# A change to a kernel

A Trainium2 kernel in raw Bass. Each change is traced through the code before it is run; then its result is given, and at the end why.

## The inputs

From the reference program:

~~~python
D_MODEL = 2048
BATCH = 1
SEQ = 256
DEPTH = 2
N_MIXERS = 2
N_HEADS = 16
HEAD_DIM = D_MODEL // N_HEADS
D_FF = 4 * D_MODEL
CONV_WIDTH = 3
Q_BLOCK = 128
N_ATTN_LAYERS = (DEPTH + 1) // 2
N_CONV_LAYERS = DEPTH // 2
N_MOD = 6
DEEPNORM_ALPHA = (2.0 * DEPTH) ** 0.25
DEEPNORM_BETA = (8.0 * DEPTH) ** -0.25
LN_EPS = 1e-5
MOD_INIT_SCALE = 0.1
kernel_name = "hybrid_stickbreak_shortconv_deepnorm_adaln"
_drawn_inputs = setup_inputs
def setup_inputs(seed: int = 0) -> dict:
    key = jax.random.key(seed)
    ks = jax.random.split(key, 20)
    d, f = D_MODEL, D_FF
    nrm = jax.random.normal
    x = nrm(ks[0], (BATCH, SEQ, d), jnp.float32)
    c = nrm(ks[1], (BATCH, d), jnp.float32)
    mod_w = nrm(ks[2], (DEPTH, d, N_MOD * d), jnp.float32) * (d ** -0.5) * MOD_INIT_SCALE
    mod_b = nrm(ks[3], (DEPTH, N_MOD * d), jnp.float32) * 0.01
    ln_g = 1.0 + 0.02 * nrm(ks[4], (DEPTH, 2, d), jnp.float32)
    ln_b = 0.02 * nrm(ks[5], (DEPTH, 2, d), jnp.float32)
    v_col_scale = jnp.concatenate([jnp.ones((2 * d,), jnp.float32),
                                   jnp.full((d,), DEEPNORM_BETA, jnp.float32)])
    attn_w_qkv = nrm(ks[6], (N_ATTN_LAYERS, d, 3 * d), jnp.float32) * (d ** -0.5) * v_col_scale
    attn_w_o = nrm(ks[7], (N_ATTN_LAYERS, d, d), jnp.float32) * (d ** -0.5) * DEEPNORM_BETA
    conv_w_in = nrm(ks[8], (N_CONV_LAYERS, d, 3 * d), jnp.float32) * (d ** -0.5)
    conv_w = nrm(ks[9], (N_CONV_LAYERS, CONV_WIDTH, d), jnp.float32) * (CONV_WIDTH ** -0.5)
    conv_b = nrm(ks[10], (N_CONV_LAYERS, d), jnp.float32) * 0.01
    conv_w_out = nrm(ks[11], (N_CONV_LAYERS, d, d), jnp.float32) * (d ** -0.5) * DEEPNORM_BETA
    mlp_w1 = nrm(ks[12], (DEPTH, d, f), jnp.float32) * (d ** -0.5) * DEEPNORM_BETA
    mlp_b1 = nrm(ks[13], (DEPTH, f), jnp.float32) * 0.01
    mlp_w2 = nrm(ks[14], (DEPTH, f, d), jnp.float32) * (f ** -0.5) * DEEPNORM_BETA
    mlp_b2 = nrm(ks[15], (DEPTH, d), jnp.float32) * 0.01
    return {"x": x, "c": c, "mod_w": mod_w, "mod_b": mod_b, "ln_g": ln_g, "ln_b": ln_b,
            "attn_w_qkv": attn_w_qkv, "attn_w_o": attn_w_o,
            "conv_w_in": conv_w_in, "conv_w": conv_w, "conv_b": conv_b, "conv_w_out": conv_w_out,
            "mlp_w1": mlp_w1, "mlp_b1": mlp_b1, "mlp_w2": mlp_w2, "mlp_b2": mlp_b2}
def setup_inputs(seed=0):
    import zlib
    import numpy as np
    out = dict(_drawn_inputs(seed))
    spreads = {}
    factors = {'mod_b': 5.646, 'conv_b': 8.0, 'mlp_b1': 8.0, 'mlp_b2': 5.372}
    for name, (base, spread) in spreads.items():
        noise = np.random.default_rng([zlib.crc32(name.encode()), seed]).standard_normal(out[name].shape)
        drawn = base * np.exp(spread * noise) if base else spread * noise
        out[name] = __import__('jax').numpy.asarray(drawn.astype(out[name].dtype))
    for name, factor in factors.items():
        out[name] = (out[name] * factor).astype(out[name].dtype)
    return out
~~~

## The kernel

This version passes the check below. Parts that the changes do not touch are left out, as marked.

~~~python
from contextlib import ExitStack
import numpy as np
import concourse.bass as bass
from concourse import mybir
F32 = mybir.dt.float32
F32R = mybir.dt.float32r
ALU = mybir.AluOpType
ACT = mybir.ActivationFunctionType
P = 128
CREDIT_RAW = 8
CREDIT_SPLIT = 4
CREDIT_BANKS = 2
# ... lines 13 to 15 left out
def build_trunk(nc, x, c, mod_w, mod_b, ln_g, ln_b, attn_w_qkv, attn_w_o,
                conv_w_in, conv_w, conv_b, conv_w_out, mlp_w1, mlp_b1, mlp_w2, mlp_b2, out):
    _, T, D = x.shape
    DEPTH = mod_w.shape[0]
    FF = mlp_w1.shape[2]
    KT = D // P
    TT = T // P
    HEADS = KT
    GC = 512
    GT = GC // P
    NCH = 8
    CK = KT // NCH
    NG = D // GC
    FC = FF // D
    SLOTS = 4
# ... lines 31 to 37 left out
    W_O = 3 * NG
    W_MLP = [W_O + NG, 0]
# ... lines 40 to 43 left out
    W_TAIL = [W_O, W_CIN - NG, W_COUT, W_END - NG]
    N_CHUNKS = W_END * NCH
    S_CONV = NG * FC
    S_MLP = [0, S_CONV + 2 * NG]
    U_MLP = [0, NG * FC + 3 * NG]
    U_CIN = NG * FC
    TURN_AFTER = 0
# ... lines 51 to 59 left out
    N_VISITS = len(VISITS)
    QC = QKV * PART_CH
    BANK0 = N_VISITS - W_O
# ... lines 63 to 89 left out
    def reduced(b):
        return sum(not is_gate(i) for i in range(2, b + 1))
    def mods_written(b):
        return 2 * STARTS + sum(not is_gate(i) for i in range(STARTS, b + 1))
    def chained(i):
        if i < START_TILES:
            return i // PAIRS * PART_OPS + 2 * (i % PAIRS + 1)
        return 2 * PART_OPS + i - START_TILES + 1
    def tile_loaded(i):
        return 16 * sum(2 if s < START_TILES else 1 for s in range(i % RING, i + 1, RING))
    def block_chained(b):
        return PART_OPS * (b + 1) if b < 2 else chained(KT * b - 1)
    AHEAD = 4
    N_O, N_HEADS, N_MLP0 = W_O * NCH, W_O * NCH + SLOTS, W_MLP[0] * NCH
# ... lines 104 to 114 stand in the diff
        return PAIRS + (n - 1) * PAIRS // (LEADING - 1)
# ... lines 116 to 122 stand in the diff
    def h_highs(n, t, q):
        return n * TT * NG + H_HIGH_ORDER.index((t, q)) + 1
    def h_lows(n, t, q):
        return n * TT * NG + H_LOW_ORDER.index((t, q)) + 1
    TILES_OF = [tiles_early(n) for n in range(N_MLP0)]
    done = TILES_FIRST + N_HEAD_TILES + sum(TILES_OF)
    for n0, n1, unit in ((N_MLP0 + 8, W_TAIL[1] * NCH + 20, UNITS + SHIFT_F),
                         (W_CIN * NCH + 8, W_COUT * NCH + 20, UNITS + SCALE_F),
                         (W_MLP[1] * NCH + 12, W_MLP[1] * NCH + 160, UNITS + GATE_F)):
        first, last, free = done, block_of(unit) * KT, 0
        TILES_OF += [0] * (n0 - len(TILES_OF))
        while done < last:
            n, now = len(TILES_OF), 0
            wanted = first + (n - n0 + 1) * (last - first) / (n1 - n0)
            while n >= free and done + now < min(wanted, last) and now < 2:
                now += 1
                if (done + now) % KT == 0:
                    b = (done + now) // KT
                    late = 3 if is_gate(b) else 0
                    SUMS_AFTER[n + late], WRITE_AFTER[n + late + 4], free = b, b, n + late + 4
# ... lines 143 to 145 left out
    GATE_AT = {n: b for n, b in SUMS_AFTER.items() if is_gate(b)}
    TILE_AT = [TILES_FIRST]
    for n in range(N_CHUNKS):
        TILE_AT.append(TILE_AT[-1] + TILES_OF[n] + (N_HEAD_TILES if n == N_HEADS - 1 else 0))
# ... lines 150 to 157 left out
    with ctx:
# ... lines 159 to 171 left out
        hid_high = sb("hid_high", [P, KT, T], F32R)
        hid_low = sb("hid_low", [P, KT, T], F32R)
        y = sb("y", [P, KT, T])
        res = sb("res", [P, TT, D])
        h_high = sb("h_high", [P, KT, T], F32R)
        h_low = sb("h_low", [P, KT, T], F32R)
# ... lines 178 to 194 left out
        vec = sb("vec", [P, V_ALL])
        mod = sb("mod", [P, DEPTH * MODT])
        cond = sb("cond", [P, 2, KT])
        coef = sb("coef", [P, LNS - 1, 3, KT])
        coef0 = sb("coef0", [P, KT])
        ident = sb("ident", [P, P])
        ones = sb("ones", [P, P], F32R)
        neg_ones = sb("neg_ones", [P, P])
        neg_tri = sb("neg_tri", [P, P])
        stats = sb("stats", [P, TT, NG, 6])
        sums = sb("sums", [P, WT])
        moments = sb("moments", [P, TT, 2])
        roots = sb("roots", [P, TT, 3])
# ... lines 208 to 219 stand in the diff
        def x_in_ps(k):
            return bank[5 + k % GT // 2][:, T * (k % 2):T * (k % 2 + 1)]
        def h0_pieces(b):
            if b == 0:
                return [(slice(k, k + 1), stage[:, 0, k:k + 1]) for k in range(GT // 2)]
            return [(start_tiles(b), stage[:, 0, GT // 2:GT] if b == 1 else stage[:, (b - 1) % 2])]
        H0_PIECES = [sum(len(h0_pieces(i)) for i in range(b + 1)) for b in range(STARTS)]
        LEAD = 3
        STEPS = HEADS + 3
        c_in = sem("c_in")
        c_turned = sem("c_turned")
        small_in = sem("small_in")
        x_in = sem("x_in")
# ... lines 233 to 240 left out
        chunk_mult = sem("chunk_mult")
        banks_free = sem("banks_free")
# ... lines 243 to 254 left out
        mod_reduced = sem("mod_reduced")
# ... lines 256 to 268 left out
        att_hi, att_lo = sem("att_hi"), sem("att_lo")
# ... lines 270 to 317 left out
        def chunk_slots(n):
            if n // NCH == END and n % NCH < SLOTS:
                halves = [t[:, :, :].rearrange("p k t -> p (k t)").rearrange("p (s c n) -> p s c n", s=SLOTS, c=CK)
                          for t in (h_high, h_low)]
# ... lines 322 to 327 left out
        rows_loop = flat(stage[:, 0]).rearrange("p (t n) -> p t n", t=TT)
# ... lines 329 to 338 left out
        def _(sp_):
            mod_units = mod_rows[0].rearrange("p k (u n) -> p k u n", n=D)
            def weights(w):
                if w < W_MLP[0]:
                    return wo_rows, 0, (w - W_O) * GC
# ... lines 344 to 392 left out
            for n in range(FIRST_STEP, N_HEADS + AHEAD):
# ... lines 394 to 399 left out
            heads0 = TILE_AT[N_HEADS] - N_HEAD_TILES
            for i in range(AHEAD):
                load_chunk(N_HEADS + AHEAD + i)
                load_tiles(heads0 + i * N_HEAD_TILES // AHEAD, heads0 + (i + 1) * N_HEAD_TILES // AHEAD)
            load_tiles(TILE_AT[N_HEADS], TILE_AT[N_HEADS + AHEAD])
            for n in range(N_HEADS + 2 * AHEAD, N_CHUNKS):
# ... lines 406 to 414 left out
        def _(pool):
# ... lines 416 to 436 left out
            def step(ins):
                n_coef[0] += 1
                ins.then_inc(coefs, 1)
                pool.wait_ge(coefs, n_coef[0])
            def coefficients(n):
# ... lines 442 to 448 left out
                step(pool.tensor_scalar(k[:, SC1], mod[:, sc:sc + KT], 1.0, 1.0, ALU.add, ALU.mult))
                step(pool.tensor_tensor(k[:, A_], k[:, SC1], g, ALU.mult))
                step(pool.tensor_tensor(k[:, B_], k[:, SC1], b, ALU.mult))
                step(pool.tensor_tensor(k[:, B_], k[:, B_], mod[:, sh:sh + KT], ALU.add))
# ... lines 453 to 461 left out
        def _(act):
# ... lines 463 to 477 left out
            act.nop().then_inc(banks_free, CREDIT_BANKS)
# ... lines 479 to 481 left out
            act.activation(vec[:, 0:V_CW], bank[7][:, 0:V_CW], ACT.Copy).then_inc(turned_out, 1)
            act.activation(vec[:, V_CW:V_ALL], bank[6][:, 0:V_ALL - V_CW], ACT.Copy).then_inc(turned_out, 1)
# ... lines 484 to 498 left out
            def high(n):
                if n in GATE_AT:
                    b = GATE_AT[n]
                    act.wait_ge(mod_chain, block_chained(b))
                    if gates_split(b) > 1:
                        act.wait_ge(mod_sums, previous_gate(b) + 1)
                    act.activation(gate_high[:, :], mod_acc[:, b % 2, :], ACT.Copy).then_inc(gate_upper, 1)
                act.wait_ge(raw_in[n % NCH], n // NCH * 16 + 16)
                act.wait_ge(chunk_mult, free_after(n) + 1 + CREDIT_SPLIT)
                act.activation(chunk_slots(n)[0], raw[:, n % NCH], ACT.Copy).then_inc(high_done, 1)
            def highs(w, late=None, first=SLOTS):
                for j in range(first, NCH):
                    high(w * NCH + j)
                    if late and j == SLOTS:
                        late()
                for j in range(SLOTS):
                    high((w + 1) * NCH + j)
                act.wait_ge(chunk_mult, w * NCH + (CREDIT_SPLIT + NCH))
            def soft_log(s):
# ... lines 518 to 521 left out
                act.activation(e, z_ps[s % 4][:, 0:ZC], ACT.Abs).then_inc(att_act, 1)
# ... lines 523 to 533 left out
            def take_out(v):
                act.wait_ge(chunk_mult, LAST_CHUNK[v] + 1 + CREDIT_SPLIT)
# ... lines 536 to 539 left out
                ins.then_inc(parts_out if goes_on(v + 2) else banks_free, 1)
            def put_back(v):
# ... lines 542 to 544 left out
                ins.then_inc(banks_free, 1)
            def make_h0(b):
                act.wait_ge(cond_dve, b + 4)
                act.wait_ge(turned, 5 + max(b, 1))
                for ks, rows in h0_pieces(b):
# ... lines 550 to 553 left out
                    act.activation(h_high[:, ks, :], rows, ACT.Copy).then_inc(h0_high, 1)
            visit_at = {n + SLOTS: v for v, n in LAST_CHUNK.items()}
            high(0)
            make_h0(0)
            for n in range(1, N_O + SLOTS):
# ... lines 559 to 570 left out
                high(n)
# ... lines 572 to 575 left out
            def empty(par, dst):
                act.activation(dst(0), bank[2 * par][:, :], ACT.Copy)
                act.activation(dst(1), bank[2 * par + 1][:, :], ACT.Copy).then_inc(banks_free, 1)
            def copy_rows(par, dst):
                act.activation(dst[:, 0, :], bank[2 * par][:, :], ACT.Copy)
                act.activation(dst[:, 1, :], bank[2 * par + 1][:, :], ACT.Copy).then_inc(rows_done, 1)
            def output_high(o):
                act.wait_ge(att_o, o + 1)
                act.activation(h_high[:, o, :], o_ps[o % 2], ACT.Copy).then_inc(att_hi, 1)
            for s in range(2, HEADS + 2):
                if LEAD <= s < HEADS:
                    soft_log(s)
                a = s - 2
                act.wait_ge(att_cum, a + 1)
                if a >= 3:
                    act.wait_ge(att_o, a - 2)
# ... lines 592 to 597 stand in the diff
                i = (n * TT + t) * NG + q
                act.wait_ge(xn_turned, i + 1)
                if t:
                    act.wait_ge(h_done, h_lows(n, 0, q))
                elif n:
                    act.wait_ge(h_done, h_lows(n - 1, 1, q))
                for m in range(GT):
                    k = q * GT + m
                    ins = act.activation(turned_h(q)[:, m, :], x_ps[i % NG][:, m * P:(m + 1) * P], ACT.Identity,
                                         scale=coef[:, n, A_, k:k + 1], bias=coef[:, n, B_, k:k + 1])
                ins.then_inc(x_free, 1)
            def make_h_high(n, t, q):
                act.wait_ge(x_free, (n * TT + t) * NG + q + 1)
                act.activation(h_high[:, q * GT:(q + 1) * GT, toks(t)], turned_h(q), ACT.Copy).then_inc(h_high_done, 1)
            def make_both(n, t, q):
                make_h(n, t, q)
                make_h_high(n, t, q)
            def root(n, t):
                i = n * TT + t
                var, r = roots[:, t, 0:1], roots[:, t, 1:2]
                act.wait_ge(ln_chain, 5 * i + 2)
                act.activation(r, var, ACT.Ln).then_inc(root_act, 1)
                act.wait_ge(root_act, 2 * i + 1)
                act.activation(r, r, ACT.Exp, scale=-0.5).then_inc(root_act, 1)
# ... lines 622 to 628 stand in the diff
                for j in range(SLOTS, NCH):
                    high((w0 + NG - 1) * NCH + j)
                if n == LNS - 1:
                    root(n, 0)
                    root(n, 1)
                    return
                after = (w0 + NG) * NCH
                high(after)
                root(n, 0)
                for j in range(1, SLOTS):
                    high(after + j)
                act.wait_ge(coefs, COEF_DONE[n])
                make_both(n, 0, 0)
                make_both(n, 0, 1)
                make_h(n, 0, 2)
                root(n, 1)
                make_h_high(n, 0, 2)
                make_h(n, 0, 3)
                make_both(n, 1, 0)
                high(after + SLOTS)
                make_both(n, 1, 1)
                make_h_high(n, 0, 3)
                make_both(n, 1, 2)
                high(after + SLOTS + 1)
                make_both(n, 1, 3)
                high(after + SLOTS + 2)
                high(after + SLOTS + 3)
                load_rows(n, g_row, b_row)
            def hidden_group(layer, f, g, late):
                highs(f * (2 * NG) + g + W_MLP[layer], late, SLOTS if f or g else NCH)
                copy_rows(g % 2, rows_loop)
            def turned_hidden(layer, f, g):
# ... lines 661 to 664 left out
                for m in range(GT):
                    at = f * KT + g * GT + b1 + m
                    ins = act.activation(feat[:, m, :], bank[2 * (g % 2) + m // 2][:, T * (m % 2):T * (m % 2 + 1)],
                                         ACT.Relu, bias=vec[:, at:at + 1])
                ins.then_inc(banks_free, 1)
                act.wait_ge(banks_free, w + BANK0 + CREDIT_BANKS + 1)
# ... lines 671 to 674 left out
                act.activation(hid_high[:, g * GT:(g + 1) * GT, :], feat, ACT.Copy).then_inc(hidden_high, 1)
            def mlp(layer):
                for f in range(FC):
# ... lines 678 to 681 left out
                    if f < FC - 1:
                        for g in range(NG):
                            highs(f * (2 * NG) + g + W_MLP[layer] + NG,
                                  None if g else lambda: turned_hidden(layer, f, NG - 1))
                tail(2 * layer + 1, lambda: turned_hidden(layer, FC - 1, NG - 1))
            tail(0)
            mlp(0)
            def turned_conv(i):
                g, par = i % NG, i % 2
                act.wait_ge(rows_turned, U_CIN + i + 1)
# ... lines 692 to 696 left out
            for i in range(3 * NG):
                highs(W_CIN + i, (lambda: turned_conv(i - 1)) if i else None, SLOTS if i else NCH)
                copy_rows(i % 2, rows_loop)
                if i < NG:
                    load_later(1, i)
            tail(2, lambda: turned_conv(3 * NG - 1))
            mlp(1)
        @block.vector
        def _(dve):
# ... lines 706 to 714 left out
            def add_tiles(i0, i1):
                for i in range(i0, i1):
# ... lines 717 to 719 left out
                    if b == 0:
# ... lines 721 to 735 left out
                        continue
# ... lines 737 to 743 left out
            def write_block(b):
                dve.wait_ge(mod_sums, b + 1)
                if not is_gate(b) and b > 1:
                    for i, ps in enumerate(turned_sums(b)):
                        dve.tensor_reduce(sums[:, i * GT:(i + 1) * GT], ps[:, :].rearrange("p (m n) -> p m n", m=GT),
                                          mybir.AxisListType.X, ALU.add).then_inc(mod_reduced, 1)
                    dve.wait_ge(mod_reduced, 2 * reduced(b))
                if b < STARTS:
                    ks = start_tiles(b)
                    n = ks.stop - ks.start
                    dve.wait_ge(turned_out, 2)
                    for part, unit in ((0, SHIFT_M), (1, SCALE_M)):
                        t = unit * KT + ks.start
                        dve.tensor_tensor(mod[:, t:t + n], (sums if b > 1 else mod_ps)[:, n * part:n * (part + 1)],
                                          vec[:, V_MODB + t:V_MODB + t + n], ALU.add).then_inc(mod_done, 1)
                    dve.wait_ge(mod_done, 2 * (b + 1))
                    dve.tensor_scalar(coef0[:, ks], mod[:, t:t + n], 1.0, 1.0, ALU.add, ALU.mult
                                      ).then_inc(cond_dve, 1)
                    return
                unit, half = unit_of(b)
                if is_gate(b):
                    dve.wait_ge(gate_in, 16 * (GATES.index(unit) + 1))
                    for i in range(2):
                        row = gate_row[:, half * WIDE + i * GC:half * WIDE + (i + 1) * GC]
                        dve.tensor_tensor(row, row, gate_ps[i][:, :], ALU.add).then_inc(gate_done, 1)
                    return
                t = unit * KT + half * WT
                dve.tensor_tensor(mod[:, t:t + WT], sums[:, 0:WT], vec[:, V_MODB + t:V_MODB + t + WT],
                                  ALU.add).then_inc(mod_done, 1)
            def low_h0(b):
                pieces = h0_pieces(b)
                for i, (ks, rows) in enumerate(pieces):
                    dve.wait_ge(h0_high, H0_PIECES[b] - len(pieces) + i + 1)
                    dve.tensor_tensor(h_low[:, ks, :], rows, h_high[:, ks, :].bitcast(F32), ALU.subtract
                                      ).then_inc(h0_done, 1)
            def low(n):
                dve.wait_ge(high_done, n + 1)
                high, low_ = chunk_slots(n)
                dve.tensor_tensor(low_, raw[:, n % NCH], high.bitcast(F32), ALU.subtract).then_inc(raw_used, 1)
            def step(n):
                low(n)
                if n in GATE_AT:
                    b = GATE_AT[n]
                    dve.wait_ge(gate_upper, gates_split(b))
                    dve.tensor_tensor(gate_low[:, :], mod_acc[:, b % 2, :], gate_high[:, :].bitcast(F32), ALU.subtract
                                      ).then_inc(gate_split, 1)
                if n in WRITE_AFTER:
                    write_block(WRITE_AFTER[n])
                add_tiles(TILE_AT[n], TILE_AT[n] + TILES_OF[n])
                if n % QC == QC - 1 and n // QC + 1 < QUARTERS:
                    low_h0(n // QC + 2)
            def steps(w, between=None, late=None, late_at=SLOTS, each=None, first=SLOTS):
                for j in range(first, SLOTS + NCH):
                    if between and j == NCH:
                        between()
                    step(w * NCH + j)
                    if late and j == late_at:
                        late()
                    if each:
                        each(j - SLOTS)
            add_tiles(0, PAIRS)
            write_block(0)
            low(0)
            low_h0(0)
            for n in range(1, LEADING):
                add_tiles(start_tile(n), start_tile(n + 1))
                low(n)
            add_tiles(start_tile(LEADING), START_TILES)
            step(LEADING)
            write_block(1)
            step(LEADING + 1)
            low_h0(1)
            for n in range(LEADING + 2, N_O + 1):
                step(n)
            def softplus(s):
                dve.wait_ge(att_l, s + 1)
                if s >= 3:
                    dve.wait_ge(att_cum, s - 2)
                dve.scalar_tensor_tensor(out=sp[s % 3], in0=z_ps[s % 4][:, 0:ZC], scalar=0.0,
                                         in1=soft[s % 2], op0=ALU.max, op1=ALU.add).then_inc(att_sp, 1)
            softplus(0)
            for n in range(N_O + 1, N_O + SLOTS - 1):
                step(n)
            for s in range(1, LEAD):
                softplus(s)
            step(N_O + SLOTS - 1)
            head_tile = TILE_AT[N_HEADS] - N_HEAD_TILES
# ... lines 831 to 846 stand in the diff
                    dve.wait_ge(half_mult, n + 1)
                else:
                    dve.wait_ge(chunk_mult, w * NCH + CREDIT_SPLIT + NCH)
                dve.wait_ge(gate_done, 2 * HALVES * (n + 1))
                ins = dve.scalar_tensor_tensor(out=scaled[:, t, :], in0=gate_row[:, cols(g)], scalar=1.0,
                                               in1=bank[2 * (g % 2) + t][:, :], op0=ALU.add, op1=ALU.mult)
                if t == 0:
                    ins.then_inc(ln_tmp, 1)
                    dve.wait_ge(ln_tmp, n * NG + g + 1)
                else:
                    ins.then_inc(banks_free, 1)
                    dve.wait_ge(banks_free, BANK0 + CREDIT_BANKS + w + 1)
                rows = res[:, t, cols(g)]
                if n % 2 == 0:
                    ins = dve.scalar_tensor_tensor(out=rows, in0=rows, scalar=ALPHA, in1=scaled[:, t, :],
                                                   op0=ALU.mult, op1=ALU.add)
                else:
                    ins = dve.tensor_tensor(rows, rows, scaled[:, t, :], ALU.add)
# ... lines 865 to 867 left out
            def take_both(n, g):
                for t in range(TT):
                    take(n, g, t)
# ... lines 871 to 889 left out
            def normalise(n, t, q):
                dve.tensor_scalar(res[:, t, cols(q)], res[:, t, cols(q)], moments[:, t, 0:1], roots[:, t, 1:2],
                                  ALU.subtract, ALU.mult).then_inc(xn_done, 1)
            def low_h(n, t, q):
                dve.wait_ge(h_high_done, h_highs(n, t, q))
                hs = slice(q * GT, (q + 1) * GT)
                dve.tensor_tensor(h_low[:, hs, toks(t)], turned_h(q), h_high[:, hs, toks(t)].bitcast(F32),
                                  ALU.subtract).then_inc(h_done, 1)
            def residual(n, i):
                rows = res[:, i // HALVES % TT, i % HALVES * WIDE:(i % HALVES + 1) * WIDE]
                part = slice(i % HALVES * WIDE, (i % HALVES + 1) * WIDE)
                dve.wait_ge(rows_in, 32 * (n + 1))
                dve.wait_ge(xn_turned, (n + 1) * TT * NG)
                if i < TT * HALVES:
                    ins = dve.tensor_tensor(rows, rows, g_row[:, part], ALU.mult)
                else:
                    dve.wait_ge(res_done, 2 * TT * HALVES * n + i - TT * HALVES + 1)
                    ins = dve.tensor_tensor(rows, rows, b_row[:, part], ALU.add)
                ins.then_inc(res_done, 1)
# ... lines 909 to 915 stand in the diff
                    if j == (HELD - 1 if n < LNS - 1 else NCH - 1):
                        take_both(n, NG - 2)
                take(n, NG - 1, 0)
                if n == LNS - 1:
                    return
                after = last + NCH
                variance(n, 0)
                step(after)
                newton(n, 0)
                for q in range(NG):
                    normalise(n, 0, q)
                step(after + 1)
                step(after + 2)
                low_h(n, 0, 0)
                take(n, NG - 1, 1)
                variance(n, 1)
                low_h(n, 0, 1)
                newton(n, 1)
                for q in range(NG):
                    normalise(n, 1, q)
                step(after + 3)
                low_h(n, 1, 0)
                low_h(n, 0, 2)
                low_h(n, 1, 1)
                step(after + 4)
                low_h(n, 0, 3)
                low_h(n, 1, 2)
                step(after + 5)
                step(after + 6)
                low_h(n, 1, 3)
                step(after + 7)
            tail(0)
            def turned_hidden(layer, f, g):
                dve.wait_ge(hidden_high, f * NG + g + layer * NG * FC + 1)
                dve.tensor_tensor(hid_low[:, g * GT:(g + 1) * GT, :], feat,
                                  hid_high[:, g * GT:(g + 1) * GT, :].bitcast(F32), ALU.subtract
# ... lines 952 to 963 left out
            def up_group(layer, f, g):
# ... lines 965 to 970 left out
                steps(f * (2 * NG) + g + W_MLP[layer], None, late, SLOTS + 1, each, SLOTS if f or g else NCH)
            def down_group(layer, f, g):
                w = f * (2 * NG) + g + W_MLP[layer] + NG
                steps(w, None, None if g else lambda: turned_hidden(layer, f, NG - 1), SLOTS + 1)
                dve.wait_ge(y_in, 16 * TT * (layer + 1))
                dve.wait_ge(chunk_mult, w * NCH + CREDIT_SPLIT + NCH)
                for t in range(TT):
                    yt = y_tok[:, t, cols(g)]
                    ins = dve.tensor_tensor(yt, yt, bank[2 * (g % 2) + t][:, :], ALU.add)
                ins.then_inc(banks_free, 1)
            def mlp(layer):
# ... lines 982 to 987 left out
                tail(2 * layer + 1, lambda: turned_hidden(layer, FC - 1, NG - 1))
            mlp(0)
            def turned_conv(i):
# ... lines 991 to 993 left out
                dve.wait_ge(banks_free, w + BANK0 + CREDIT_BANKS + 1)
                if i > NG:
                    dve.wait_ge(post_done, CREDIT_STAGE + S_CONV + i - NG)
                if i >= 2 * NG:
                    hg = hid_high[:, g * GT:(g + 1) * GT, :]
# ... lines 999 to 1002 left out
                    dve.tensor_tensor(hid_low[:, g * GT:(g + 1) * GT, :], feat, hg.bitcast(F32), ALU.subtract
# ... lines 1004 to 1010 left out
                for tap in (2, 1, 0):
                    for m in range(GT):
# ... lines 1013 to 1020 left out
                        else:
                            ins = dve.scalar_tensor_tensor(out=yt, in0=src, scalar=vec[:, at:at + 1], in1=yt,
# ... lines 1023 to 1026 left out
            for i in range(3 * NG):
                steps(W_CIN + i, None, (lambda: turned_conv(i - 1)) if i else None, SLOTS + 1,
                      (lambda k: residual(1, k)) if i == 1 else None, SLOTS if i else NCH)
            tail(2, lambda: turned_conv(3 * NG - 1))
# ... lines 1031 to 1033 left out
            for t in range(TT):
# ... lines 1035 to 1039 left out
                for q in range(NG):
                    rows = res[:, t, cols(q)]
                    dve.scalar_tensor_tensor(out=rows, in0=rows, scalar=mean, in1=g_last[:, cols(q)],
                                             op0=ALU.subtract, op1=ALU.mult).then_inc(out_mean, 1)
# ... lines 1044 to 1047 left out
        def _(pe):
            pe.nop().then_inc(chunk_mult, CREDIT_SPLIT)
# ... lines 1050 to 1055 left out
            for b, n in enumerate(rows):
                dst = bank[7 if b < 3 else 6]
# ... lines 1058 to 1070 left out
            def feature_row(dsts, k, wh, wl, first, last):
                for m in range(GT):
                    c = slice(m * P, (m + 1) * P)
                    dst = dsts[m // 2][:, T * (m % 2):T * (m % 2 + 1)]
                    pe.matmul(dst, wh[:, c], h_high[:, k, :], start=first and m % 2 == 0, stop=False,
                              skip_group_check=True)
                    pe.matmul(dst, wh[:, c], h_low[:, k, :], start=False, stop=False, skip_group_check=True)
                    ins = pe.matmul(dst, wl[:, c], h_high[:, k, :], start=False, stop=last,
                                    skip_group_check=True)
                return ins
            def token_row(par, t, k, wh, wl, high, low, first, last):
                dst, c = bank[2 * par + t][:, :], slice(t * P, (t + 1) * P)
                pe.matmul(dst, high[:, k, c], wh, start=first, stop=False, skip_group_check=True)
                pe.matmul(dst, high[:, k, c], wl, start=False, stop=False, skip_group_check=True)
                return pe.matmul(dst, low[:, k, c], wh, start=False, stop=last, skip_group_check=True)
            def turn(u, par, rows):
                pe.wait_ge(rows_done, u + 1)
                for m in range(GT):
                    for t in range(TT):
                        at = T * (m % 2) + P * t
                        ins = pe.transpose(bank[2 * par + m // 2][:, at:at + P], rows[:, t, m * P:(m + 1) * P],
                                           ident[:])
                ins.then_inc(rows_turned, 1)
            def sum_mod(b):
                acc = mod_acc[:, b % 2, :]
                if is_gate(b):
                    pe.wait_ge(gate_split, gates_split(b))
                else:
                    pe.wait_ge(mod_chain, block_chained(b))
                if is_gate(b):
                    for i in range(2):
                        pe.matmul(gate_ps[i][:, :], ones[:], gate_high[:, cols(i)], start=True, stop=False)
                        ins = pe.matmul(gate_ps[i][:, :], ones[:], gate_low[:, cols(i)], start=False, stop=True)
                elif b > 1:
                    for t in range(WT):
                        dst = turned_sums(b)[t // GT][:, t % GT * P:(t % GT + 1) * P]
                        ins = pe.transpose(dst, acc[:, t * P:(t + 1) * P], ident[:])
                else:
                    for t in range(WT // 2):
                        ins = pe.matmul(mod_ps[:, t:t + 1], acc[:, t * P:(t + 1) * P], ones[:, 0:1].bitcast(F32),
                                        start=True, stop=True)
                ins.then_inc(mod_sums, 1)
            def sum_after(n):
                if n in SUMS_AFTER:
                    sum_mod(SUMS_AFTER[n])
            pe.wait_ge(consts, 6)
            def scores(s):
                z = z_ps[s % 4]
                if s >= 4:
                    pe.wait_ge(att_a, s - 3)
                pe.matmul(z[:, 0:T], k_t[:, s, 0:P], q_t[:, s, :], start=True, stop=False,
                          skip_group_check=True)
# ... lines 1123 to 1129 stand in the diff
            for n, (v, jj) in enumerate(CHUNKS):
                r, g, jjs = VISITS[v]
                if jj == jjs[0]:
                    pe.wait_ge(banks_free, v + 1)
                pe.wait_ge(raw_used, CREDIT_RAW + n + 1)
                wh, wl = w_high[:, n % SLOTS], w_low[:, n % SLOTS]
                for kk in range(CK):
                    k = CK * jj + kk
                    pe.wait_ge(h0_done, k + 1 if r == 0 and jj == 0 else H0_PIECES[r + 1])
                    begins, ends = r == 0 and k == 0, k == GT - 1
                    if g < QK:
                        ins = feature_row(start_ps(v), r * GT + k, wh[:, kk, :], wl[:, kk, :], begins, ends)
                    else:
                        for t in range(TT):
                            ins = token_row(v % 2, t, r * GT + k, wh[:, kk, :], wl[:, kk, :], h_high, h_low,
                                            begins, ends)
                ins.then_inc(chunk_mult, 1)
                if n == LEADING - 2:
                    sum_mod(1)
                sum_after(n)
# ... lines 1150 to 1155 left out
            def chunk(w, par, j, tiles, high, low):
                pe.wait_ge(raw_used, w * NCH + CREDIT_RAW + j + 1)
                wh, wl = chunk_slots(w * NCH + j)
                for kk in range(CK):
                    for t in tiles:
                        k = CK * j + kk
                        ins = token_row(par, t, k, wh[:, kk, :], wl[:, kk, :], high, low, k == 0, k == KT - 1)
                return ins
            def group(w, par, high, low, ready=None, hook=None, hook_at=TURN_AFTER):
                pe.wait_ge(banks_free, w + BANK0 + 1)
                for j in range(NCH):
                    if ready:
                        ready(j)
                    chunk(w, par, j, range(TT), high, low).then_inc(chunk_mult, 1)
                    if hook and j == hook_at:
                        hook()
                    sum_after(w * NCH + j)
            def last_group(n, par, high, low, ready=None):
                w = W_TAIL[n] + NG - 1
                pe.wait_ge(banks_free, w + BANK0 + 1)
                alone = 0 if w == END else NCH - HELD
                for j in range(alone):
                    if ready:
                        ready(j)
                    chunk(w, par, j, range(TT), high, low).then_inc(chunk_mult, 1)
                    sum_after(w * NCH + j)
                for j in range(alone, NCH):
                    if ready:
                        ready(j)
                    ins = chunk(w, par, j, (0,), high, low)
                ins.then_inc(half_mult, 1)
                for j in range(alone, NCH):
                    chunk(w, par, j, (1,), high, low).then_inc(chunk_mult, 1)
# ... lines 1189 to 1200 left out
            def first_group(n):
                w = W_TAIL[n] + NG
                pe.wait_ge(banks_free, w + BANK0 + 1)
                for t in range(TT):
                    for j in range(SLOTS):
                        pe.wait_ge(h_done, h_lows(n, t, j * CK // GT))
                        ins = chunk(w, 0, j, (t,), h_high, h_low)
                        if t:
                            ins.then_inc(chunk_mult, 1)
                        elif j == SLOTS - 2:
                            turn_xn(n, 1, range(NG))
                for j in range(SLOTS, NCH):
                    pe.wait_ge(h_done, h_lows(n, 1, j * CK // GT))
                    chunk(w, 0, j, range(TT), h_high, h_low).then_inc(chunk_mult, 1)
                    sum_after(w * NCH + j)
            def sums(a):
                z, m = z_ps[a % 4], sp[a % 3]
# ... lines 1218 to 1222 left out
            def output(o):
                dst = o_ps[o % 2]
                if o == 0:
                    pe.wait_ge(banks_free, BANK0 + CREDIT_BANKS + W_O)
                pe.wait_ge(att_am, o + 1)
                if o >= 2:
                    pe.wait_ge(att_lo, o - 1)
                pe.matmul(dst, v_tok[:, 0, o * P:(o + 1) * P], probs[:, o % 3, 0:T],
                          start=True, stop=False, skip_group_check=True)
                pe.matmul(dst[:, P:T], v_tok[:, 1, o * P:(o + 1) * P], probs[:, o % 3, T:ZC],
                          start=False, stop=True, skip_group_check=True).then_inc(att_o, 1)
            def heads(s):
                if LEAD <= s < HEADS:
                    scores(s)
                if 2 <= s < HEADS + 2:
# ... lines 1238 to 1257 stand in the diff
            def mlp(layer):
                w0, s0, u0 = W_MLP[layer], S_MLP[layer], U_MLP[layer]
                for f in range(FC):
                    wf, sf, uf = w0 + f * (2 * NG), s0 + f * NG, u0 + f * NG
                    for g in range(NG):
                        if f or g:
                            group(wf + g, g % 2, h_high, h_low, None,
                                  (lambda: turn(uf + g - 1, (g - 1) % 2, rows_loop)) if g else None)
                    def ready(j):
                        pe.wait_ge(post_done, sf + CREDIT_STAGE + CK * j // GT + 1)
                    def last_up():
                        turn(uf + NG - 1, (NG - 1) % 2, rows_loop)
# ... lines 1270 to 1283 stand in the diff
def kernel(**inputs):
    import concourse.bacc as bacc
    from concourse.bass_utils import run_bass_kernel_spmd
    nc = bacc.Bacc("TRN2", target_bir_lowering=False, num_devices=1, dynamic_dma_scratch_size=1024)
    arrays, args = {}, []
    for name in _INS:
        a = np.ascontiguousarray(inputs[name])
        arrays[f"in_{name}"] = a
        args.append(nc.dram_tensor(f"in_{name}", a.shape, mybir.dt.from_np(a.dtype), kind="ExternalInput").ap())
    shape = inputs["x"].shape
    out = nc.dram_tensor("out", shape, F32, kind="ExternalOutput").ap()
    build_trunk(nc, *args, out)
    r = run_bass_kernel_spmd(nc, [arrays], core_ids=[0])
    return r.results[0]["out"]
~~~

## The check

Each version is built for the chip and then run in the instruction-level simulator with its race detector on. The run must end, and the outputs must be finite and agree with the reference within bounds. A version can fail by a data race, a semaphore race, a deadlock, NaN or inf, wrong values, a read of memory that it has not written, or a refusal by the build. The simulator fills memory that was never written with NaN and refuses most reads of bytes that still belong to an earlier tile.

## Change 1, to the kernel above

~~~diff
--- before.py
+++ after.py
@@ -104,11 +104,14 @@
     FIRST_STEP = LEADING
     TILES_FIRST = START_TILES
     X_LOAD, X_TURN = 9, 14
-    HEAD_TILES = {s: 1 for s in range(3, 16)} | {16: 2, 17: 2, 18: 2, 19: 1}
+    HEAD_TILES = {s: 1 for s in range(3, 16)} | {s: 2 for s in (10, 12, 14, 16, 17, 18, 19)}
     N_HEAD_TILES = sum(HEAD_TILES.values())
-    HEADS_BLOCK, HEADS_SUM, HEADS_WRITE = 8, 12, 14
-    SUMS_AFTER = {18: 2, 38: 3, 52: 4, 69: 5, 82: 6, 92: 7, N_HEADS + 3: 9, N_HEADS + 20: 10}
-    WRITE_AFTER = {20: 2, 42: 3, 56: 4, 73: 5, 86: 6, 96: 7, N_HEADS + 7: 9, N_HEADS + 26: 10}
+    O_BEGINS = 6
+    O_CHUNK_AT = {O_BEGINS + 2 * j: j for j in range(NCH - 1)}
+    HIGH_AT = {O_BEGINS + 2 + 2 * j: N_HEADS + j for j in range(SLOTS)}
+    LOW_AT = {s + 1: n for s, n in HIGH_AT.items()}
+    SUMS_AFTER = {18: 2, 38: 3, 52: 4, 69: 5, 82: 6, 92: 7, N_HEADS + 2: 8, N_HEADS + 10: 9, N_HEADS + 21: 10}
+    WRITE_AFTER = {20: 2, 42: 3, 56: 4, 73: 5, 86: 6, 96: 7, N_HEADS + 5: 8, N_HEADS + 14: 9, N_HEADS + 26: 10}
     TWO_TILES = (10, 13, 16, 18, 30, 36, 42, 48, 54, 60, 66, 71, 76, 81, 86, 90)
     NO_TILES = (19, 20, 21, 22, 23)
     def start_tile(n):
@@ -116,7 +119,7 @@
     def tiles_early(n):
         if n < N_O:
             return 0 if n <= FIRST_STEP or n in NO_TILES else 2 if n in TWO_TILES else 1
-        return int(n < N_HEADS + 20)
+        return int(n < N_HEADS or N_HEADS + 5 <= n < N_HEADS + 21)
     TURN_BEHIND = {5: (0,), 6: (1,), 7: (2, 3)}
     H_HIGH_ORDER = [(0, 0), (0, 1), (0, 2), (1, 0), (1, 1), (0, 3), (1, 2), (1, 3)]
     H_LOW_ORDER = [(0, 0), (0, 1), (1, 0), (0, 2), (1, 1), (0, 3), (1, 2), (1, 3)]
@@ -208,12 +211,12 @@
         SC1, A_, B_ = range(3)
         bank = [ctx.enter_context(nc.psum_tensor(f"bank{i}", [P, 512], F32)) for i in range(8)]
         mod_ps = bank[4]
-        z_ps = [bank[5], bank[0], bank[6], bank[7]]
+        z_ps = [bank[5], bank[6], bank[7], bank[4]]
         o_ps = [bank[2][:, 0:T], bank[3][:, 0:T]]
         x_ps = [bank[5], bank[6], bank[7], bank[4]]
         gate_ps = [bank[4], bank[7]]
         def turned_sums(b):
-            return bank[4], bank[1 if b == HEADS_BLOCK else 7]
+            return bank[4], bank[7]
         c_ps = bank[5][:, 0:KT]
         def start_ps(v):
             return bank[2 * (v % 2)], bank[2 * (v % 2) + 1]
@@ -592,6 +595,8 @@
                 act.activation(probs[:, a % 3, :], z_ps[a % 4][:, 0:ZC], ACT.Exp).then_inc(att_a, 1)
                 if s >= 4:
                     output_high(s - 4)
+                if s in HIGH_AT:
+                    high(HIGH_AT[s])
             for o in range(HEADS - 2, HEADS):
                 output_high(o)
             def make_h(n, t, q):
@@ -622,7 +627,7 @@
             def tail(n, before=None):
                 w0 = W_TAIL[n]
                 for g in range(NG - 1):
-                    highs(w0 + g, None if g else before)
+                    highs(w0 + g, None if g else before, SLOTS if n or g else NCH)
                     if n == LNS - 1 and g == 0:
                         act.wait_ge(mod_chain, block_chained(N_BLOCKS - 1))
                         load_rows(n, g_last, b_last)
@@ -831,16 +836,15 @@
             for s in range(LEAD, STEPS + 1):
                 if s < HEADS:
                     softplus(s)
-                if s == HEADS_WRITE:
-                    write_block(HEADS_BLOCK)
                 add_tiles(head_tile, head_tile + HEAD_TILES.get(s, 0))
                 head_tile += HEAD_TILES.get(s, 0)
                 o = s - 4
-                if o < 0:
-                    continue
-                dve.wait_ge(att_hi, o + 1)
-                dve.tensor_tensor(h_low[:, o, :], o_ps[o % 2], h_high[:, o, :].bitcast(F32),
-                                  ALU.subtract).then_inc(att_lo, 1)
+                if o >= 0:
+                    dve.wait_ge(att_hi, o + 1)
+                    dve.tensor_tensor(h_low[:, o, :], o_ps[o % 2], h_high[:, o, :].bitcast(F32),
+                                      ALU.subtract).then_inc(att_lo, 1)
+                if s in LOW_AT:
+                    step(LOW_AT[s])
             def take(n, g, t):
                 w = W_TAIL[n] + g
                 if g == NG - 1 and t == 0:
@@ -909,7 +913,8 @@
             def tail(n, before=None):
                 w0 = W_TAIL[n]
                 for g in range(NG - 1):
-                    steps(w0 + g, None, (lambda: take_both(n, g - 1)) if g else before, SLOTS if g else SLOTS + 1)
+                    steps(w0 + g, None, (lambda: take_both(n, g - 1)) if g else before, SLOTS if g else SLOTS + 1,
+                          None, SLOTS if n or g else NCH)
                 last = (w0 + NG - 1) * NCH
                 for j in range(SLOTS, NCH):
                     step(last + j)
@@ -1123,7 +1128,7 @@
                 pe.matmul(z[:, T:ZC], k_t[:, s, P:T], q_t[:, s, P:T], start=False, stop=True,
                           skip_group_check=True).then_inc(att_z, 1)
             def lead_scores():
-                pe.wait_ge(banks_free, BANK0 + CREDIT_BANKS + W_O - 1)
+                pe.wait_ge(mod_reduced, 2 * reduced(7))
                 for s in range(1, LEAD):
                     scores(s)
             sum_mod(0)
@@ -1238,20 +1243,22 @@
                     sums(s - 2)
                 if s >= 3:
                     output(s - 3)
-            for s in range(2, STEPS - 2):
-                heads(s)
-                if s == HEADS_SUM:
-                    sum_mod(HEADS_BLOCK)
             def o_ready(j):
                 pe.wait_ge(att_lo, CK * (j + 1))
-            def o_ready_first(j):
-                if j in (1, 2):
-                    heads(STEPS - 3 + j)
+            def o_chunk(j):
                 o_ready(j)
-            def tail(n, high, low, ready, first_ready, before=None):
+                chunk(W_O, 0, j, range(TT), h_high, h_low).then_inc(chunk_mult, 1)
+                sum_after(W_O * NCH + j)
+            pe.wait_ge(banks_free, W_O + BANK0 + 1)
+            for s in range(2, STEPS):
+                heads(s)
+                if s in O_CHUNK_AT:
+                    o_chunk(O_CHUNK_AT[s])
+            o_chunk(NCH - 1)
+            def tail(n, high, low, ready, before=None):
                 w0 = W_TAIL[n]
-                for g in range(NG - 1):
-                    group(w0 + g, g % 2, high, low, ready if g else first_ready, None if g else before)
+                for g in range(0 if n else 1, NG - 1):
+                    group(w0 + g, g % 2, high, low, ready, None if g else before)
                 last_group(n, (NG - 1) % 2, high, low, ready)
                 if n < LNS - 1:
                     first_group(n)
@@ -1270,14 +1277,14 @@
                     if f < FC - 1:
                         for g in range(NG):
                             group(wf + NG + g, g % 2, hid_high, hid_low, ready, None if g else last_up)
-                tail(2 * layer + 1, hid_high, hid_low, ready, ready, last_up)
-            tail(0, h_high, h_low, o_ready, o_ready_first)
+                tail(2 * layer + 1, hid_high, hid_low, ready, last_up)
+            tail(0, h_high, h_low, o_ready)
             mlp(0)
             for i in range(1, 3 * NG):
                 group(W_CIN + i, i % 2, h_high, h_low, None, lambda: turn(U_CIN + i - 1, (i - 1) % 2, rows_loop))
             def conv_ready(j):
                 pe.wait_ge(post_done, CREDIT_STAGE + S_CONV + NG + CK * j // GT + 1)
-            tail(2, hid_high, hid_low, conv_ready, conv_ready, lambda: turn(U_CIN + 3 * NG - 1, 1, rows_loop))
+            tail(2, hid_high, hid_low, conv_ready, lambda: turn(U_CIN + 3 * NG - 1, 1, rows_loop))
             mlp(1)
 _INS = ["x", "c", "mod_w", "mod_b", "ln_g", "ln_b", "attn_w_qkv", "attn_w_o", "conv_w_in", "conv_w",
         "conv_b", "conv_w_out", "mlp_w1", "mlp_b1", "mlp_w2", "mlp_b2"]
~~~

### Trace

**Step 1, the hunks in order.**
- Constants: `HEAD_TILES` is redrawn and `HEADS_BLOCK/SUM/WRITE` go. `O_CHUNK_AT`, `HIGH_AT` and `LOW_AT` appear. Block 8 moves into `SUMS_AFTER`/`WRITE_AFTER`; blocks 9 and 10 move later.
- `tiles_early`: chunks 100 to 104 get no tile, 105 to 120 get one.
- `z_ps` becomes banks 5, 6, 7, 4 and bank 0 leaves it; `turned_sums` is always banks 4 and 7.
- ACT: `high(HIGH_AT[s])` inside the heads loop; `highs` in `tail(0)`, g=0 starts at `NCH`.
- DVE: the block 8 write leaves the loop, `step(LOW_AT[s])` enters; `steps` gets `first`.
- PE: `lead_scores` waits on `mod_reduced`; `o_chunk` runs inside the heads; `tail` loses `first_ready` and skips g=0 for n=0.

**Step 2, values.** `N_O`=96, `N_HEADS`=100, `STEPS`=19. `O_CHUNK_AT` = {6:0, 8:1, 10:2, 12:3, 14:4, 16:5, 18:6}, with chunk 7 after the loop. `HIGH_AT` = {8:100, 10:101, 12:102, 14:103}; `LOW_AT` = {9:100, 11:101, 13:102, 15:103}. Each of chunks 96 to 103 is split and multiplied exactly once. Then `steps(..., first=NCH)` and `highs(..., NCH)` take 104 to 107, and PE `tail(0)` starts at g=1, chunk 104. The positional arguments of `steps` line up: None, late, late_at, None, first.

**Step 3, tile counts.** Old head tiles: 13+7=20; old early tiles from chunk 96: 24. New: 10 single steps plus 7 double steps is 24, and 4+16=20. Both sum to 44, so `done` is unchanged. `LEADING` is not printed. Up to chunk 95 the early count is 106-`LEADING`, and `block_chained(2)=chained(31)` fits 16 start tiles. The old block 10 summed after chunk 120 needs 160 tiles, so `LEADING` is at most 6; at 6 the total is exactly 160. With 6, 120 tiles precede the heads, and the heads add 120 to 143. Block 8 (tiles up to 127) is complete at DVE s=10. Block 9 is complete with the heads and block 10 at step 120. Sums come at chunks 102, 110 and 121: none precedes its tiles.

**Step 4, can `mod_acc` be overwritten before its sum?** Blocks 8 and 10 share `mod_acc[:, 0]`. Tile 144 comes at step 105. That step runs `write_block(8)` first, whose `dve.wait_ge(mod_sums, b + 1)` waits for the ninth sum, and only then `add_tiles`. Block 9 starts in the heads over block 7's half, but `write_block(7)` in step 96 already waited for sum 7. Both reuses are fenced.

**Step 5, does the heads schedule deadlock?** First trip: PE s=6 runs `heads(6)`, whose `output(3)` waits `att_lo` 2, then chunk 96 with the same wait 2. DVE supplies it at s=5. ACT s=8 runs `high(100)`, needing a free slot; `free_after` is not printed, but the ring of 4 points at chunk 96, done at PE s=6. ACT s=8 already needs `att_cum` 7 from PE `heads(8)`, which is later. DVE s=9 runs `step(100)` after `softplus(9)`, which depends on ACT s=9, itself behind `high(100)`. PE s=14 multiplies chunk 100, five steps later.
Middle: s=12 multiplies chunk 99, wanting `att_lo` 8; `output(9)` has already waited 8. ACT s=14 then frees slot 3 for 103, and DVE s=15 splits it.
Last: s=18, `output(15)` waits `att_lo` 14, chunk 102 wants 14. Chunk 103 wants 16: DVE s=19 waits `att_hi` 16, which ACT raises in `output_high(15)` from `att_o` 16, issued before it on PE. No edge points backwards.

**Step 6, loads.** SP brings 104 to 107 between head tiles in six-tile slices, 24*i//4. Those reloads reuse raw slots of 96 to 99, split before DVE's s loop. Chunk 108 waits for chunk 100's slot, but all head tile loads precede it. `load_tiles(TILE_AT[N_HEADS], TILE_AT[N_HEADS + AHEAD])` is empty now. Other work hung on loads 108 to 111 would start earlier; lines 406 to 414 are left out, so nothing is claimed.

**Step 7, banks 0 and 1.** `o_chunk` accumulates into `bank[0]`, `bank[1]` across twelve head steps. Does anything else write there? Scores now use 5, 6, 7, 4 and outputs 2 and 3. By the Trainium skill's PSUM page `first_mm` clears bits over the whole bank, so a stray start would ruin the sum; none lands in 0 or 1. The earlier occupant is released by `pe.wait_ge(banks_free, W_O + BANK0 + 1)` ahead of the loop. Group 13 takes banks 2 and 3 after chunk 103 waited `att_lo` 16, so all output reads are finished.

**Step 8, banks 4, 6, 7 as score banks.** `scores(2)` writes bank 7 and `scores(3)` bank 4, both last used by block 7's transposes. The new wait is `mod_reduced >= 2 * reduced(7)`. Block 8 was not a gate, and `take` needs four `gate_done` at step 108, so the first gates are 5 and 6; non-gates are 2, 3, 4, 7, giving 8. That is met only by block 7's second reduce in step 96, ahead of `softplus(0)` on DVE, with sum 7 at chunk 92. There is no cycle.
The old wait also implied a released visit. `scores(1)` and `scores(2)` read q and k of the same four-head group as `scores(0)`; its call is in left-out lines. Later heads stand behind the moved `banks_free` wait.

**Step 9, `sum_mod(8)` at PE s=18.** It overwrites bank 4 while ACT may still read head 15's scores there (15%4=3). Is that read finished? `heads(18)` first runs `output(15)`, which waits `att_am` 16. That counts the finished probabilities of head 15, which the Exp reading bank 4 produces with `att_a`; the producer line is left out. DVE's read in `softplus(15)` precedes `sums(15)`. Bank 7 belonged to head 14, earlier still.

**Step 10, the later sums.** Sum 9 at chunk 110 overwrites banks 4 and 7, read by `write_block(8)` at step 105. Chunk 110 waits `raw_used` of low 110, behind `dve.wait_ge(mod_reduced, 2 * reduced(b))`. Sum 10 at 121 follows write 114 likewise. Is j=1 inside `alone`? Held chunks are walked twice with four weight slots, so `HELD` is at most 4 and `alone` at least 4. Write 126 precedes the `normalise` calls that feed `x_ps`, and the shift and scale coefficients are ready for the ACT wait on `coefs`.

**Step 11, operands.** ACT and DVE do their old instructions on the same SBUF buffers; `w_high` and `raw` were already occupied during the heads, so no aliasing is new there. GpSimd gains no PSUM operand. Removed names have no printed use left.

**Step 12, weighing.** Nothing printed fails. The riskiest new access is block 8's transpose into bank 4 behind head 15's Exp; `pe.wait_ge(att_am, o + 1)` closes it. Next comes `scores(2)` in bank 7, closed by the `mod_reduced` wait. The remaining doubt is in left-out lines: loads moved earlier and the readiness of q and k. The forecast is a pass.

Verdict before the run: it passes the check (chance of passing: 84 in 100).

### Result

The version passed the check. It also gave the right result on a Trainium2 chip.

## Why change 1 passed

A near version deadlocked:

~~~text
DeadlockException: Deadlock detected!
simulate(): machine quiescent with 32 timeline(s) still parked — deadlock:
  core 0 I-12854: parked on SemWait { wait: SyncWait { sync_type: semaphore, id: 133, ant_name: Some("mod_chain"), wait_mode: sem_ge_imm, wait_value: Some(178), wait_reg: None }, receive_overhead_ns: 29 }
  core 0 I-2462: parked on SemWait { wait: SyncWait { sync_type: semaphore, id: 138, ant_name: Some("mod_done"), wait_mode: sem_ge_imm, wait_value: Some(14), wait_reg: None }, receive_overhead_ns: 35 }
[cut]
~~~

From that version to this one:

~~~diff
--- before.py
+++ after.py
@@ -120,5 +120,5 @@
         if n < N_O:
             return 0 if n <= FIRST_STEP or n in NO_TILES else 2 if n in TWO_TILES else 1
-        return int(N_HEADS + 5 <= n < N_HEADS + 21)
+        return int(n < N_HEADS or N_HEADS + 5 <= n < N_HEADS + 21)
     TURN_BEHIND = {5: (0,), 6: (1,), 7: (2, 3)}
     H_HIGH_ORDER = [(0, 0), (0, 1), (0, 2), (1, 0), (1, 1), (0, 3), (1, 2), (1, 3)]
~~~

The tightest place is the supply of tiles to block 10. PE reaches `sum_mod(10)` after chunk 121 and waits there for `block_chained(10)`, the chain through tile 159. The redrawn lists bring 16 + (106 - `LEADING`) tiles by chunk 95, 4 at chunks 96 to 99, 24 in the heads and 16 at 105 to 120: 166 - `LEADING`. The term `n < N_HEADS` in `tiles_early` supplies the four.

The near version lacks only that term, so 162 - `LEADING` tiles exist by then. The pair of runs fits `LEADING` from 3 to 6; its value is not printed. The next tiles come from the schedule that starts at `N_MLP0 + 8`, chunk 136. DVE cannot get there, because PE stands at chunk 121 and DVE's `write_block(10)` at step 126 waits for its sum.

The message fits: 178 is 2 * `PART_OPS` + 144 if `PART_OPS` is 17, likely block 10, and `mod_done` 14 is `mods_written(10)` with five start blocks and 7, 8, 9, 10 not gates. The rule comes from the code: a wait placed on an in-order stream needs all its increments issued by work that does not stand behind it.

The trace in hindsight. The forecast was right. Step 3 decided it: it recounted tiles against sums and found the total exactly 160 if `LEADING` is 6; the near run shows those four tiles matter. That step rests on the unprinted `LEADING`. Step 12 ranked bank 4 as riskiest, though the sibling broke on the tile count.

False: Step 7, "across twelve head steps": s = 6 to 18 is thirteen. Step 5, "ACT s=14 then frees slot 3": PE's multiply of chunk 99 at s=12 frees it; ACT's `high(103)` refills it. Step 10, "`HELD` is at most 4 and `alone` at least 4": DVE's `tail` makes its only call `take_both(n, NG - 2)`, for `n < LNS - 1`, at `j == HELD - 1` inside `for j in range(SLOTS, NCH)`, so `HELD` is at least 5 and `alone` at most 3. Whether chunk 121 lies inside `alone` is not printed; the pass shows that its sum is issued.

Steps 5, 6, 8 and 9 name left-out lines (`free_after`, loads, q and k readiness, the `att_am` producer). The pass settles those doubts for this version; the reported chip run agrees. Step 8's gates 5 and 6 fit `mod_done` 14.

To carry over. When a change moves work between hand-written schedules, total what is produced before each consuming wait, including entries the new condition drops, and check that the remainder is not scheduled behind that wait.
